# A change to a kernel

A Trainium2 kernel in raw Bass. Each change is traced through the code before it is run; then its result is given, and at the end why.

## The inputs

From the reference program:

~~~python
D_MODEL = 1024
BATCH = 1
SEQ = 512
DEPTH = 1
SSD_EXPAND = 2
D_INNER = SSD_EXPAND * D_MODEL
SSD_HEAD_DIM = 64
SSD_HEADS = D_INNER // SSD_HEAD_DIM
SSD_GROUPS = 8
SSD_STATE = 128
SSD_CONV = 5
SSD_CHUNK = 128
CONV_DIM = D_INNER + 2 * SSD_GROUPS * SSD_STATE
ATTN_HEAD_DIM = 64
ATTN_Q_HEADS = D_MODEL // ATTN_HEAD_DIM
ATTN_KV_HEADS = 4
ATTN_WIDTH = ATTN_Q_HEADS * ATTN_HEAD_DIM
KV_WIDTH = ATTN_KV_HEADS * ATTN_HEAD_DIM
WINDOW = 128
BLOCK = 128
N_BUCKETS = 32
MAX_DISTANCE = 128
D_FF = 4 * D_MODEL
EPS = 1e-6
IN_SPLITS = (D_INNER, CONV_DIM, 2 * SSD_HEADS, ATTN_WIDTH, KV_WIDTH, KV_WIDTH, 2 * D_MODEL)
N_IN = sum(IN_SPLITS)
DEPTH_2 = 2
N_A_LAYERS = DEPTH_2 // 2
N_B_LAYERS = DEPTH_2 - N_A_LAYERS
CHUNK = 128
A_WIDTH = 2 * D_MODEL
A_GROUPS = 8
A_GROUP_CH = A_WIDTH // A_GROUPS
HEAD_DIM = 64
N_Q_HEADS = D_MODEL // HEAD_DIM
N_KV_HEADS = 4
Q_PER_KV = N_Q_HEADS // N_KV_HEADS
B_WIDTH = N_Q_HEADS * HEAD_DIM
KV_WIDTH_2 = N_KV_HEADS * HEAD_DIM
def setup_inputs(seed=0):
    out = dict(first_inputs(seed))
    for name, value in second_inputs(seed + 1).items():
        if name != "x":
            out[name + "_2"] = value
    return out
def setup_inputs(seed=0):
    import zlib
    import numpy as np
    out = dict(_drawn_inputs(seed))
    spreads = {}
    factors = {'attn_sink': 8.0, 'a_ln_g_2': 3.626, 'a_ln_b_2': 8.0}
    for name, (base, spread) in spreads.items():
        noise = np.random.default_rng([zlib.crc32(name.encode()), seed]).standard_normal(out[name].shape)
        drawn = base * np.exp(spread * noise) if base else spread * noise
        out[name] = __import__('jax').numpy.asarray(drawn.astype(out[name].dtype))
    for name, factor in factors.items():
        out[name] = (out[name] * factor).astype(out[name].dtype)
    return out
~~~

## The kernel

This version passes the check below. Parts that the changes do not touch are left out, as marked.

~~~python
from contextlib import ExitStack
import math
import numpy as np
import concourse.bass as bass
from concourse import mybir
F32 = mybir.dt.float32
FR = mybir.dt.float32r
ALU = mybir.AluOpType
ACT = mybir.ActivationFunctionType
AX = mybir.AxisListType
P = 128
TOK = 512
NT = TOK // P
DM = 1024
KT = DM // P
NCOL = 512
DI = 2048
G = 8
R = 4
HP = 64
GW = R * HP
NH = G * R
NQ = 16
EPS = 1e-6
NEG = -1.0e30
P_X0, P_Z, P_KV, P_SSD, P_QG, P_GA, P_AO, P_WO = 0, 2, 12, 13, 17, 21, 23, 25
P_MLP, P_V, P_UZ, P_A2O, P_KV2, P_QZ, P_BO, NPAN = 27, 43, 47, 55, 59, 60, 64, 66
O_X0, O_Z, O_KV, O_SSD, O_QG, O_GA, O_AO, O_WO = 0, 2, 12, 13, 15, 19, 21, 23
O_MLP, O_V, O_UZ, O_A2O, O_KV2, O_QZ, O_BO = 25, 37, 41, 49, 51, 52, 56
PC = {}
_n = 0
for _name, _w in (("pre_mix", 8), ("pre_mlp", 8), ("a_pre", 8), ("kv_norm", 8), ("b_pre", 8), ("ssd_norm", 16),
                  ("conv_w", 160), ("conv_b", 32), ("d_skip", 32), ("a_log", 64), ("dt_bias", 64),
                  ("sink1", 16), ("sink2", 16), ("b_s", 8)):
    PC[_name] = _n
    _n += _w
NPAR = _n
C_ID, C_U, C_L, C_SLOPE = 0, 128, 256, 384
NCONST = 400
class Chain:
    def __init__(self, eng, sem):
        self.eng, self.sem, self.n, self.i, self.n0, self.per = eng, sem, 0, None, 0, 0
    def __call__(self, ins):
        self.n += 1
        ins.then_inc(self.sem, 1)
        v = self.n if self.i is None else self.i * self.per + self.n
        self.eng.wait_ge(self.sem, v)
    def enter(self, i, per):
        self.i, self.per, self.n0 = i, per, self.n
    def leave(self, times):
        assert self.n - self.n0 == self.per, (self.n - self.n0, self.per)
        self.n, self.i = self.n0 + times * self.per, None
def two_blocks(nc, d, out):
    ctx = ExitStack()
    with ctx:
        map_start = (nc.sbuf_base + 31) // 32 * 32
        def at(name, offset, shape, dt=F32):
            return nc.alloc_sbuf_tensor_at(name, shape, dt, offset=map_start + offset)
        def sem(name):
            return ctx.enter_context(nc.semaphore(name))
        KB = 1024
        A0, B0, W0, RAW0, X0, R0, C0 = 0, 32 * KB, 96 * KB, 128 * KB, 144 * KB, 160 * KB, 198 * KB
        a_hi = at("a_hi", A0, [P, KT, TOK], FR)
        a_lo = at("a_lo", A0 + 16 * KB, [P, KT, TOK], FR)
        w_hi = at("w_hi", W0, [P, KT, NCOL], FR)
        w_lo = at("w_lo", W0 + 16 * KB, [P, KT, NCOL], FR)
        raw = at("raw", RAW0, [P, KT, NCOL])
        x_res = at("x_res", X0, [P, NT, DM])
        const = at("const", C0, [P, NCONST])
        par = at("par", C0 + 1600, [P, NPAR])
        c_at = C0 + 1600 + 4 * NPAR
        c_at = (c_at + 31) // 32 * 32
# ... lines 73 to 83 left out
        def col(name, i, n=1):
            return par[:, PC[name] + i:PC[name] + i + n]
        xn0 = at("xn0", B0, [P, NT, DM])
        junk0 = at("junk0", B0 + 16 * KB, [P, DM])
# ... lines 88 to 107 left out
        sq_t = at("sq_t", B0 + 62 * KB, [P, GW])
        u_raw = at("u_raw", R0 + 16 * KB, [P, 4, TOK])
        u_acc = at("u_acc", R0 + 24 * KB, [P, 4, TOK])
        e_buf = [at("e_buf0", R0 + 32 * KB, [P, TOK]), at("e_buf1", R0 + 34 * KB, [P, TOK])]
        off_t = at("off_t", R0 + 36 * KB, [P, 2, GW])
# ... lines 113 to 144 left out
        mb = [ctx.enter_context(nc.psum_tensor(f"main{m}", [P, 512], F32)) for m in range(4)]
        ab = [ctx.enter_context(nc.psum_tensor(f"aux{m}", [P, 512], F32)) for m in range(4)]
        cs_dram = nc.dram_tensor("cs_rows", (2, G, R, TOK), F32, kind="Internal").ap()
        rel_dram = nc.dram_tensor("rel_rows", (NQ, P * TOK), F32, kind="Internal").ap()
# ... lines 149 to 153 left out
        bank_free = sem("bank_free")
        def one_up(count):
            return count + 1
        def load_quarter(eng, p, q):
            if isinstance(p, int):
                src = d["w_stream"][p, q]
            else:
                src = d["w_stream"][bass.ds(p, 1), q].rearrange("o p n -> p (o n)")
            eng.dma_start(raw[:, 2 * q:2 * q + 2, :].rearrange("p k n -> p (k n)"), src) \
               .then_inc(raw_landed[q], 16)
        def make_hi(eng, p, k, first=False):
            if k % 2 == 0:
                eng.wait_ge(raw_landed[k // 2], (p + 1) * 16)
            if not first:
                eng.wait_ge(step_done, (p - 1) * 8 + k + 1)
            eng.activation(w_hi[:, k, :], raw[:, k, :], ACT.Copy).then_inc(hi_done, 1)
        def make_lo(eng, p, k):
            eng.wait_ge(hi_done, p * 8 + k + 1)
            eng.tensor_tensor(w_lo[:, k, :], raw[:, k, :], w_hi[:, k, :].bitcast(F32),
                              ALU.subtract).then_inc(lo_done, 1)
        def main_step(eng, p, k, act_hi, act_lo, feature_major, og, first=True, last=True, free_wait=True,
                      before=None, after=None):
            eng.wait_ge(lo_done, p * 8 + k + 1)
            for m in range(4):
                if first and k == 0 and free_wait:
                    eng.wait_ge(bank_free, (og - 1) * 4 + m + 1)
                if before is not None:
# ... lines 181 to 195 left out
        def wait_full(eng, p, og, m):
            if m < 3:
                eng.wait_ge(bank_full, og * 3 + m + 1)
            else:
                eng.wait_ge(step_done, p * 8 + 8)
# ... lines 201 to 207 left out
        dve_chain, act_chain = sem("dve_chain"), sem("act_chain")
        class NormOperand:
            def __init__(self, name, src, outs, tiles=KT, src_col=0, banks=(0, 1)):
                self.src, self.outs, self.tiles, self.src_col, self.banks = src, outs, tiles, src_col, banks
                self.turned, self.hi, self.ready = sem(name + "_turned"), sem(name + "_hi"), sem(name + "_ready")
            def pe(self, eng, ks=None):
                for k in ks if ks is not None else range(self.tiles):
                    b = ab[self.banks[k % 2]]
                    if k >= 2:
                        eng.wait_ge(self.ready, (k - 1) * len(self.outs))
                    for m in range(NT):
                        c = self.src_col + k * P
                        t = eng.transpose(b[:, m * P:m * P + P], self.src[:, m, c:c + P], ident)
                    t.then_inc(self.turned, 1)
            def act(self, eng, ks=None):
                for k in ks if ks is not None else range(self.tiles):
                    eng.wait_ge(self.turned, k + 1)
                    for gain, hi, lo in self.outs:
                        eng.activation(hi(k), ab[self.banks[k % 2]][:, :], ACT.Copy, scale=gain(k)).then_inc(self.hi, 1)
            def dve(self, eng, ks=None):
                for k in ks if ks is not None else range(self.tiles):
                    eng.wait_ge(self.hi, (k + 1) * len(self.outs))
                    for gain, hi, lo in self.outs:
                        eng.scalar_tensor_tensor(lo(k), ab[self.banks[k % 2]][:, :], gain(k), hi(k).bitcast(F32),
                                                 ALU.mult, ALU.subtract).then_inc(self.ready, 1)
        def to_a(gain):
            return (gain, lambda k: a_hi[:, k, :], lambda k: a_lo[:, k, :])
        def to_b(gain):
            return (gain, lambda k: b_hi[:, k, :], lambda k: b_lo[:, k, :])
        norm_sq, norm_ms, norm_rs, norm_xn = sem("norm_sq"), sem("norm_ms"), sem("norm_rs"), sem("norm_xn")
        class RowNorm:
            def __init__(self, i, dst, junk_t, s):
                self.i, self.dst, self.junk, self.s = i, dst, junk_t, s
            def act(self, eng, ready):
                for m in range(NT):
                    ready(eng, m)
                    if m:
                        eng.wait_ge(norm_sq, self.i * NT + m)
                    eng.activation(self.junk[:, :], x_res[:, m, :], ACT.Square,
                                   accum_out=small[:, self.s + m:self.s + m + 1]).then_inc(norm_sq, 1)
            def dve_ms(self, eng):
                eng.wait_ge(norm_sq, self.i * NT + NT)
                v = small[:, self.s:self.s + NT]
                eng.tensor_scalar(v, v, 1.0 / DM, EPS, ALU.mult, ALU.add).then_inc(norm_ms, 1)
            def pool(self, eng):
                eng.wait_ge(norm_ms, self.i + 1)
                v = small[:, self.s:self.s + NT]
                eng.tensor_tensor(v, v, minus_half.broadcast_to((P, NT)), ALU.pow).then_inc(norm_rs, 1)
            def dve_scale(self, eng):
                eng.wait_ge(norm_rs, self.i + 1)
                for m in range(NT):
                    eng.tensor_scalar(self.dst[:, m, :], x_res[:, m, :], small[:, self.s + m:self.s + m + 1], None,
                                      ALU.mult).then_inc(norm_xn, 1)
            def pe_wait(self, eng):
                eng.wait_ge(norm_xn, self.i * NT + NT)
        minus_half = small[:, 0:1]
        res_sq, res_ms, res_rs, res_new, res_gain = sem("res_sq"), sem("res_ms"), sem("res_rs"), sem("res_new"), sem("res_gain")
        class Residual:
            def __init__(self, i, pan, og, gain_row, s, out_panels=2):
                self.i, self.p, self.og, self.gain_row, self.s, self.np = i, pan, og, gain_row, s, out_panels
            def load_gain(self, eng):
                eng.dma_start(g_row[:, :], row_bcast(d[self.gain_row], 0, DM)).then_inc(res_gain, 16)
            def dve_take(self, eng, n, add=False, og=None, p=None):
                og = self.og + n if og is None else og
                p = self.p + (n + 1) * self.np - 1 if p is None else p
                for m in range(NT):
                    wait_full(eng, p, og, m)
                    f = fb[:, m, n * NCOL:(n + 1) * NCOL]
                    if add:
                        eng.tensor_tensor(f, f, mb[m][:, :], ALU.add).then_inc(bank_free, 1)
                    else:
                        eng.tensor_copy(f, mb[m][:, :]).then_inc(bank_free, 1)
            def act_sq(self, eng, n, og=None):
                og = self.og + n if og is None else og
                for m in range(NT):
                    i = n * NT + m
                    eng.wait_ge(bank_free, og * 4 + m + 1)
                    if i:
                        eng.wait_ge(res_sq, self.i * 2 * NT + i)
                    eng.activation(junk[:, 0:NCOL], fb[:, m, n * NCOL:(n + 1) * NCOL], ACT.Square,
                                   accum_out=small[:, self.s + i:self.s + i + 1]).then_inc(res_sq, 1)
            def dve_ms(self, eng, ch):
                eng.wait_ge(res_sq, (self.i + 1) * 2 * NT)
                v, w = small[:, self.s:self.s + NT], small[:, self.s + NT:self.s + 2 * NT]
                ch(eng.tensor_tensor(v, v, w, ALU.add))
                eng.tensor_scalar(v, v, 1.0 / DM, EPS, ALU.mult, ALU.add).then_inc(res_ms, 1)
            def pool(self, eng):
                eng.wait_ge(res_ms, self.i + 1)
                v = small[:, self.s:self.s + NT]
                eng.tensor_tensor(v, v, minus_half.broadcast_to((P, NT)), ALU.pow).then_inc(res_rs, 1)
            def dve_add(self, eng, ch):
                eng.wait_ge(res_rs, self.i + 1)
                eng.wait_ge(res_gain, 16 * (self.i + 1))
                for m in range(NT):
                    f = fb[:, m, :]
                    ch(eng.scalar_tensor_tensor(f, f, small[:, self.s + m:self.s + m + 1], g_row[:, :], ALU.mult, ALU.mult))
                    eng.tensor_tensor(x_res[:, m, :], x_res[:, m, :], f, ALU.add).then_inc(res_new, 1)
                eng.wait_ge(res_new, (self.i + 1) * NT)
            def wait_new(self, eng, m):
                eng.wait_ge(res_new, self.i * NT + m + 1)
        def row_bcast(ap, off, n):
            return bass.AP(ap.tensor, off, [[0, P], [1, n]])
        norm0 = RowNorm(0, xn0, junk0, 4)
        op0 = NormOperand("op0", xn0, [to_a(lambda k: col("pre_mix", k))])
        conv_done, silu_done = sem("conv_done"), sem("silu_done")
        turned = sem("turned")
        aux_free = [sem("aux2_free"), sem("aux3_free")]
        decay_landed = [sem(f"decay_landed{h}") for h in range(R)]
        xdt_done, xw_done, skip_done = sem("xdt_done"), sem("xw_done"), sem("skip_done")
        arg_done, decay_done, t_done = sem("arg_done"), sem("decay_done"), sem("t_done")
        states_full = sem("states_full")
        y_full, off_full, gated = sem("y_full"), sem("off_full"), sem("gated")
        y_sq, y_ms, y_rs, y_normed = sem("y_sq"), sem("y_ms"), sem("y_rs"), sem("y_normed")
        off_scaled = sem("off_scaled")
        op_y = NormOperand("op_y", y_all, [(lambda k: col("ssd_norm", k), lambda k: f_hi[:, k, :], lambda k: f_lo[:, k, :])], tiles=16)
        TILES = [2, 3, 0, 1]
        OFF = [(0, 1), (3, 0), (1, 0), (1, 1), (2, 0), (2, 1)]
        def load_decay(eng, g, r):
            if isinstance(g, int):
                src = bass.AP(cs_dram.tensor, (g * R + r) * TOK, [[0, P], [NH * TOK, 2], [1, TOK]])
            else:
                row = cs_dram[:, bass.ds(g, 1), r, :]
                src = bass.AP(row.tensor, row.offset, [[0, P], [NH * TOK, 2], [1, TOK]])
            eng.dma_start(dmat[r][:, :, :], src).then_inc(decay_landed[r], 16)
        def per_head(arr, c0, cn, dr, g):
            v = arr[:, c0:c0 + cn, dr * NH:dr * NH + NH]
            v = v[:, :, bass.ds(g * R, R)]
            return v.unsqueeze(3).broadcast_to((P, cn, R, HP))
        def y_group(g):
            return y_all[:, :, bass.ds(g * GW, GW)]
        def pe_turn(eng, g, part):
            bank = part % 2
            if not (isinstance(g, int) and part < 2):
                eng.wait_ge(aux_free[bank], g * 5 + part // 2)
            eng.wait_ge(silu_done, g * 4 + part + 1)
            b = ab[2 + bank]
            for c in range(NT):
                cs = slice(c * P, c * P + P)
                if part == 1:
                    x = eng.matmul(b[:, cs], u_acc[:, 2, cs], c_st[:, cs], start=True, stop=True)
                else:
                    x = eng.transpose(b[:, cs], u_acc[:, (2, None, 0, 1)[part], cs], ident)
            x.then_inc(turned, 1)
        def pe_states(eng, g, i):
            if i == 0:
                eng.wait_ge(xw_done, g * 2 + 2)
            eng.wait_ge(aux_free[i % 2], g * 5 + (2 + i // 2))
            for dr in range(2):
                c = i if dr == 0 else 3 - i
                x = eng.matmul(ab[2 + i % 2][:, dr * GW:(dr + 1) * GW], b_tok[:, c, :], xw[:, dr, c, :], start=True, stop=True)
            x.then_inc(states_full, 1)
        def pe_y(eng, g, r):
            eng.wait_ge(t_done, g * 4 + r + 1)
            for c in range(NT):
                for dr in range(2):
                    x = eng.matmul(ab[c // 2][:, (c % 2) * GW + r * HP:(c % 2) * GW + r * HP + HP],
                                   dmat[r][:, dr, c * P:c * P + P], xdt[:, dr, c, r * HP:r * HP + HP],
                                   start=(dr == 0), stop=(dr == 1))
            x.then_inc(y_full, 1)
        def pe_off(eng, g, i):
            bank = (i + 1) % 2
            if i == 0:
                eng.wait_ge(aux_free[0], g * 5 + 4)
            eng.wait_ge(aux_free[bank], g * 5 + (3, 4, 4)[i])
            for n in (2 * i, 2 * i + 1):
                c, dr = OFF[n]
                h = c - 1 if dr == 0 else 2 - c
                x = eng.matmul(ab[2 + bank][:, (n % 2) * GW:(n % 2) * GW + GW], c_st[:, c * P:c * P + P], hst[:, h, dr, :],
                               start=True, stop=True)
            x.then_inc(off_full, 1)
        v_turned, v_in, k_cur_in = sem("v_turned"), sem("v_in"), sem("k_cur_in")
        logits, biased, maxed = sem("logits"), sem("biased"), sem("maxed")
        exp_done, sink_exp, den_done = sem("exp_done"), sem("sink_exp"), sem("den_done")
        p_turned, p_in, values, att_out = sem("p_turned"), sem("p_in"), sem("values"), sem("att_out")
        class Attention:
            def __init__(self, i, width, o, sink):
                self.b, self.w, self.o, self.sink = 2 * i, width, o, sink
            def span(self, c):
                lo = max(c - 1, 0)
                hi = min(c + (1 if self.w == 384 else 0), NT - 1)
                return lo, hi - lo + 1, (lo - (c - 1)) * P
            def act_take_kv(self, eng, p, og):
                for m in range(4):
                    wait_full(eng, p, og, m)
                    dst = kt_sb[:, m, :] if m < 2 else vt_sb[:, m - 2, :]
                    eng.activation(dst, mb[m][:, :], ACT.Copy).then_inc(bank_free, 1)
            def pe_turn_v(self, eng, og):
                for j in range(2):
                    eng.wait_ge(bank_free, og * 4 + 3 + j)
                    for c in range(NT):
                        t = eng.transpose(ab[j][:, c * P:c * P + P], vt_sb[:, j, c * P:c * P + P], ident)
                    t.then_inc(v_turned, 1)
            def act_v(self, eng):
                for j in range(2):
                    eng.wait_ge(v_turned, self.b + j + 1)
                    eng.activation(v_sb[:, :, j * P:j * P + P], ab[j][:, :].rearrange("p (c n) -> p c n", c=NT),
                                   ACT.Copy).then_inc(v_in, 1)
            def act_take_q(self, eng, j, p, og):
                eng.wait_ge(logits, one_up(j * 32 + self.b * 32))
                eng.activation(k_cur[:, :], kt_sb[:, bass.ds(j, 1), :].rearrange("p o n -> p (o n)"), ACT.Copy).then_inc(k_cur_in, 1)
                for m in range(4):
                    wait_full(eng, p, og, m)
                    eng.activation(q_sb[:, m, :], mb[m][:, :], ACT.Copy, scale=0.125).then_inc(bank_free, 1)
            def pe_logits(self, eng, j, t, c, og):
                half, r = t // 4, t % 4
                if t == 0 and c == 0:
                    eng.wait_ge(bank_free, og * 4 + 4)
                    eng.wait_ge(k_cur_in, j + (self.b + 1))
# ... lines 416 to 424 left out
            def pe_turn_p(self, eng, j, t, c):
                n = j * 32 + (self.b * 32 + t * 4 + c)
                lo, nb, off = self.span(c)
                eng.wait_ge(exp_done, one_up(n + 1))
                eng.wait_ge(p_in, one_up(n))
                for b in range(nb):
                    x = eng.transpose(ab[2][:, b * P:b * P + P], pr[t % 2][:, c, off + b * P:off + b * P + P], ident)
                x.then_inc(p_turned, 1)
# ... lines 433 to 446 left out
            def dve_logits(self, eng, ch, j, t):
# ... lines 448 to 463 left out
                eng.wait_ge(exp_done, one_up(j * 32 + (self.b * 32 + t * 4)))
                eng.tensor_scalar(ng, mx, sk, -1.0, ALU.max, ALU.mult).then_inc(maxed, 1)
            def sink_col(self, j, t):
                return par[:, bass.ds(j * 8 + PC[self.sink] + t, 1)]
            def act_exp(self, eng, j, t):
# ... lines 469 to 471 left out
                sm = 36 + 4 * (t % 2)
                eng.wait_ge(den_done, one_up(j * 8 + (self.b * 8 + max(t - 1, 0))))
                eng.wait_ge(values, one_up(j * 32 + (self.b * 32 + max(t - 1, 0) * 4)))
                for c in range(NT):
                    eng.activation(pr[t % 2][:, c, 0:self.w], lg[:, c, 0:self.w], ACT.Exp,
# ... lines 477 to 480 left out
            def act_turned(self, eng, j, t):
                for c in range(NT):
                    n = j * 32 + (self.b * 32 + t * 4 + c)
                    lo, nb, off = self.span(c)
                    eng.wait_ge(p_turned, n + 1)
                    if not (t == 0 and c < 2):
                        eng.wait_ge(values, one_up(n - 1))
                    else:
                        eng.wait_ge(values, one_up(j * 32 + self.b * 32))
                    eng.activation(pt[c % 2][:, 0:nb * P], ab[2][:, 0:nb * P], ACT.Copy).then_inc(p_in, 1)
# ... lines 491 to 535 left out
        def ao(k):
            return a_hi[:, k, :], a_lo[:, k, :]
        def bo(k):
            return b_hi[:, k, :], b_lo[:, k, :]
        def y_dst(j, k, in_a, in_b):
            if isinstance(j, int):
                return in_a[:, (j - 2) * 4 + k, :]
            return in_b[:, bass.ds(j * 4 + k, 1), :].rearrange("p o t -> p (o t)")
        def rel_bias(j):
            v = rel_dram[bass.ds(j * 8, 8), :]
            return bass.AP(rel_dram.tensor, v.offset + 127, [[TOK - 1, P], [P * TOK, 8], [1, 384]])
        def gate_bias(j):
            v = d["b_gate"][bass.ds(j * NCOL, NCOL)]
            return bass.AP(v.tensor, v.offset, [[0, P], [1, NCOL]])
# ... lines 550 to 565 left out
        def _(pool):
# ... lines 567 to 575 left out
            with pool.Fori(0, P_Z + 1) as p:
                for k in range(KT):
                    make_lo(pool, p, k)
            def ssd_pool(gp, half):
                g = gp * 2 + half
                for dr in range(2):
# ... lines 582 to 621 left out
        def _(act):
            ch = Chain(act, act_chain)
            def hi(p, ks=range(KT), first=False):
                for k in ks:
                    make_hi(act, p, k, first)
            def load(dst, src, signal):
                act.dma_start(dst, src).then_inc(signal, 16)
            def load_bgate(i):
                load(bgate[:, :], row_bcast(d["b_gate"], i * NCOL, NCOL), bg_landed)
# ... lines 631 to 666 left out
            def take_x(p):
                for m in range(4):
                    wait_full(act, p, p, m)
                    act.activation(u_raw[:, m, :], mb[m][:, :], ACT.Copy).then_inc(bank_free, 1)
            def silu(g, n):
                m = TILES[n]
                act.wait_ge(conv_done, g * 4 + n + 1)
                act.activation(c_st[:, :] if m == 3 else u_acc[:, m, :], u_acc[:, m, :], ACT.Silu).then_inc(silu_done, 1)
            def take_turned(g, part):
                act.wait_ge(turned, g * 4 + part + 1)
                if part == 0:
                    act.activation(b_tok[:, :, :].rearrange("p c n -> p (c n)"), ab[2][:, :], ACT.Copy).then_inc(aux_free[0], 1)
                else:
                    t = part - 2
                    act.wait_ge(skip_done, g)
                    act.activation(x_tok[:, :, t * P:(t + 1) * P], ab[2 + t][:, :].rearrange("p (c n) -> p c n", c=NT), ACT.Copy).then_inc(aux_free[t], 1)
# ... lines 683 to 695 left out
            def ssd_act(gp, half):
                g = gp * 2 + half
                last = isinstance(gp, int) and half == 1
                def slots(a, b):
                    for s in range(a, b):
                        q = half * 12 + s
                        if isinstance(gp, int) and q >= 16:
                            break
                        make_hi(act, gp * 3 + (P_Z + 1 + q // 8), q % 8)
                def decay_exp(r):
                    act.wait_ge(arg_done, g * 4 + r + 1)
                    act.activation(e_buf[r % 2][:, :], e_buf[r % 2][:, :], ACT.Exp).then_inc(decay_done, 1)
                if half == 0:
                    take_x(gp * 3 + 1)
                decay_exp(0)
                decay_exp(1)
                slots(0, 4)
                if half == 1:
                    if last:
                        att1.act_take_kv(act, P_KV, O_KV)
                    else:
                        take_x(gp * 3 + (P_Z + 1))
                decay_exp(2)
                decay_exp(3)
                slots(4, 7)
                if not last:
                    for r in range(R):
                        act.wait_ge(y_full, g * 4 + (r + 1))
                        load_decay(act, g + 1, r)
                slots(7, 8)
                if half == 0:
                    for m in range(4):
                        wait_full(act, gp * 3 + P_Z, gp * 3 + O_Z, m)
                        act.activation(sz[:, m, :], mb[m][:, :], ACT.Silu).then_inc(bank_free, 1)
                if not last:
                    silu(g + 1, 0)
                    silu(g + 1, 1)
                    slots(8, 9)
                    silu(g + 1, 2)
                    silu(g + 1, 3)
                    slots(9, 10)
                    take_turned(g + 1, 0)
                    slots(10, 11)
                    take_turned(g + 1, 2)
                    slots(11, 12)
                    take_turned(g + 1, 3)
                act.wait_ge(gated, g + 1)
                for c in range(NT):
                    if c:
                        act.wait_ge(y_sq, g * 4 + c)
                    act.activation(sq_t[:, :], y_group(g)[:, c, :], ACT.Square,
                                   accum_out=ssq[:, bass.ds(g * NT + c, 1)]).then_inc(y_sq, 1)
            with act.Fori(0, 3) as gp:
                ssd_act(gp, 0)
                ssd_act(gp, 1)
            ssd_act(3, 0)
            ssd_act(3, 1)
            op_y.act(act, [0, 1])
            for k in range(14):
                hi(P_SSD + 1 + k // 8, [k % 8])
                op_y.act(act, [k + 2])
# ... lines 757 to 794 left out
            for k in range(KT):
                hi(P_AO + 2, [k])
                if k >= 3 and k < 7:
                    op_mix.act(act, [k - 3])
            op_mix.act(act, range(4, KT))
# ... lines 800 to 807 left out
            for h in range(2):
                base, ob = P_MLP + 8 * h, O_MLP + 6 * h
                hi(base + 1)
                with act.Fori(0, 4) as i:
# ... lines 812 to 815 left out
                    for m in range(4):
                        act.wait_ge(f_sq, i * 4 + (16 * h + m + 1))
                        act.activation(f_hi[:, bass.ds(i * 4 + m, 1), :].rearrange("p o t -> p (o t)"), relu[:, m, :], ACT.Copy).then_inc(f_act, 1)
                    for k in range(KT):
                        make_hi(act, i + (base + 2), k)
# ... lines 821 to 849 left out
            def take_u(j):
                for m in range(4):
                    wait_full(act, j * 2 + P_UZ, j * 2 + O_UZ, m)
                    act.wait_ge(sp_y, one_up(j * 4))
                    act.activation(gu[:, m, :], mb[m][:, :], ACT.Gelu_apprx_tanh).then_inc(bank_free, 1)
            def take_z(j):
                for m in range(4):
                    wait_full(act, j * 2 + (P_UZ + 1), j * 2 + (O_UZ + 1), m)
                    act.wait_ge(yt_turned, one_up(j * 4))
                    act.activation(sz2[:, m, :], mb[m][:, :], ACT.Silu).then_inc(bank_free, 1)
            def y_hi(j):
                for k in range(4):
                    act.wait_ge(yt_turned, one_up(j * 4 + k + 1))
                    dst = y_dst(j, k, a_hi, b_hi)
                    act.activation(dst, ab[k % 2][:, :], ACT.Copy).then_inc(yt_hi, 1)
# ... lines 865 to 897 left out
            with act.Fori(0, 2) as j:
# ... lines 899 to 907 left out
                for m in range(4):
                    act.wait_ge(bank_free, j * 8 + (4 * (O_QZ + 1) + m + 1))
                    act.wait_ge(z_gate, one_up(j * 4))
                    act.activation(gt[:, m, :], mix[:, m, bass.ds(j * NCOL, NCOL)], ACT.Tanh, scale=0.5).then_inc(z_tanh, 1)
            op_o2.act(act)
            act.wait_ge(z_gate, one_up(8))
# ... lines 914 to 918 left out
        def _(pe):
            def panel(p, og, operand, feature_major, ready=None, first=True, last=True, free_wait=True, aux=None, k_off=0):
                for k in range(KT):
                    if ready is not None:
                        pe.wait_ge(*ready(k))
                    h, l = operand(k + k_off)
                    main_step(pe, p, k, h, l, feature_major, og, first, last, free_wait)
                    if aux is not None:
                        aux(k)
            def turned_panel(op, p, og, operand, feature_major, per=1, last=True):
                op.pe(pe, [0, 1])
                panel(p, og, operand, feature_major, ready=lambda k: (op.ready, (k + 1) * per), last=last,
                      aux=lambda k: op.pe(pe, [k + 2]) if k + 2 < KT else None)
# ... lines 932 to 961 left out
            def turn_first(k):
                if k == 4:
                    pe.wait_ge(dt_dve, 4)
                    pe.wait_ge(rel_dve, 1)
                    pe.wait_ge(dt_act, 10)
                    pe_turn(pe, 0, 0)
                    pe_turn(pe, 0, 1)
                if k == 5:
                    pe_turn(pe, 0, 2)
                if k == 6:
                    pe_turn(pe, 0, 3)
            panel(1, 1, ao, True, aux=turn_first)
            def ssd_pe(gp, half):
                g = gp * 2 + half
                last = isinstance(gp, int) and half == 1
# ... lines 977 to 993 left out
            def fo(k):
                return f_hi[:, k, :], f_lo[:, k, :]
            def y_turn(k):
                pe.wait_ge(y_normed, k // 2 + 1)
                op_y.pe(pe, [k])
# ... lines 999 to 1002 left out
                    def under(k, n=n, kp=kp):
                        if n == 0 and 8 * kp + k + 2 < 16:
                            y_turn(8 * kp + k + 2)
                        if n == 1 and kp == 0 and k == 1:
                            att1.pe_turn_v(pe, O_KV)
# ... lines 1008 to 1014 left out
                    def before(m):
                        if t:
                            att.pe_turn_p(pe, j, t - 1, m)
                    def after(m):
                        if t:
                            att.pe_values(pe, j, t - 1, m)
                        if m < 2:
                            att.pe_logits(pe, j, t, m + 2, og)
# ... lines 1023 to 1033 left out
            def turn_mix(k):
                if k == 3:
                    pe.wait_ge(ao_mul, 4)
                if k >= 3 and k < 7:
                    op_mix.pe(pe, [k - 3])
# ... lines 1039 to 1061 left out
            def pe_spatial(j):
                pe.wait_ge(v_norm, NT)
                pe.wait_ge(ws_masked, j + 1)
                pe.wait_ge(yt_ready, one_up(j * 4))
                for c in range(NT):
                    pe.wait_ge(sp_y, one_up(j * 4))
                    for g2 in range(2):
                        x = pe.matmul(ab[c][:, g2 * GW:(g2 + 1) * GW], ws_cur[:, g2, :], vv[:, c, bass.ds(j * NCOL + g2 * GW, GW)],
                                      start=True, stop=True)
                    x.then_inc(sp_full, 1)
            def pe_y_turn(j):
                pe.wait_ge(sp_y, one_up(j * 4 + 4))
                for k in range(4):
                    if k >= 2:
                        pe.wait_ge(yt_ready, one_up(j * 4 + k - 1))
                    for c in range(NT):
                        x = pe.transpose(ab[k % 2][:, c * P:c * P + P], sz2[:, c, k * P:k * P + P], ident)
                    x.then_inc(yt_turned, 1)
# ... lines 1080 to 1087 left out
            def aux_last(k):
                if k == 1:
                    pe_spatial(3)
                if k == 4:
                    pe_y_turn(3)
            for n in range(2):
                for kp in range(2):
                    panel(P_A2O + 2 * n + kp, O_A2O + n, ao if kp else bo, False, first=(kp == 0), last=(kp == 1),
                          ready=(lambda k, kp=kp: (yt_ready, one_up(8 * kp + k + 1))), aux=aux_last if (n, kp) == (0, 0) else None)
            norm3.pe_wait(pe)
            turned_panel(op3, P_KV2, O_KV2, bo, True, per=2)
            att2.pe_turn_v(pe, O_KV2)
            with pe.Fori(0, 2) as j:
# ... lines 1101 to 1106 left out
        def _(dve):
# ... lines 1108 to 1112 left out
            t = [x[:, :, :] for x in sp_t]
            bias = par[:, PC["dt_bias"]:PC["dt_bias"] + 64].unsqueeze(1).broadcast_to((P, NT, 64))
            dve.wait_ge(dt_pe, 2)
            ch(dve.tensor_tensor(t[0], ab[3][:, 0:256].rearrange("p (c h) -> p c h", h=64), bias, ALU.add))
            dve.scalar_tensor_tensor(t[1], t[0], -1.0, t[0], ALU.mult, ALU.max).then_inc(dt_dve, 1)
            dve.wait_ge(dt_act, 3)
            ch(dve.tensor_scalar(t[3], t[2], 2.0, None, ALU.add))
            ch(dve.reciprocal(t[3], t[3]))
            ch(dve.tensor_tensor(t[2], t[2], t[3], ALU.mult))
            ch(dve.tensor_tensor(t[3], t[2], t[2], ALU.mult))
            ch(dve.tensor_scalar(t[4], t[3], 1.0 / 15, None, ALU.mult))
            for n in (13, 11, 9, 7, 5, 3):
                ch(dve.scalar_tensor_tensor(t[4], t[4], 1.0 / n, t[3], ALU.add, ALU.mult))
            ch(dve.scalar_tensor_tensor(t[4], t[4], 1.0, t[2], ALU.add, ALU.mult))
            ch(dve.tensor_scalar(t[4], t[4], 2.0, None, ALU.mult))
            ch(dve.scalar_tensor_tensor(dt_sb[:, :, :], t[0], 0.0, t[4], ALU.max, ALU.add))
            a_row = sp_t[7][:, 0, :].unsqueeze(1).broadcast_to((P, NT, 64))
            dve.scalar_tensor_tensor(t[5], dt_sb[:, :, :], -1.0, a_row, ALU.mult, ALU.mult).then_inc(dt_dve, 1)
            dve.wait_ge(dt_act, 9)
            dve.tensor_tensor(t[6], ab[0][:, 0:256].rearrange("p (c h) -> p c h", h=64), cs_sb[:, :, :], ALU.subtract).then_inc(dt_dve, 1)
            dve.wait_ge(dt_pe, 4)
            dve.tensor_copy(cst_sb[:, :], ab[2][0:64, :]).then_inc(dt_dve, 1)
            dve.wait_ge(rel_pe, 1)
            dve.tensor_copy(rel_row[:, :], ab[3][0:NQ, :]).then_inc(rel_dve, 1)
            def conv(g, taken):
                for n, m in enumerate(TILES):
                    dve.wait_ge(bank_free, taken + (m + 1))
                    u, acc = u_raw[:, m, :], u_acc[:, m, :]
                    def tap(k):
                        return par[:, bass.ds(g * 20 + (PC["conv_w"] + m * 5 + k), 1)]
                    ch(dve.tensor_scalar(acc, u, tap(2), par[:, bass.ds(g * 4 + (PC["conv_b"] + m), 1)], ALU.mult, ALU.add))
                    for k in (0, 1, 3, 4):
                        s = k - 2
                        o0, o1_, i0 = max(0, -s), TOK - max(0, s), max(0, s)
                        ins = dve.scalar_tensor_tensor(acc[:, o0:o1_], u[:, i0:i0 + o1_ - o0], tap(k), acc[:, o0:o1_], ALU.mult, ALU.add)
                        if k == 4:
                            ins.then_inc(conv_done, 1)
                        else:
                            ch(ins)
            def mask_cb(g):
                dve.wait_ge(turned, g * 4 + 2)
                for dr, mask in enumerate((mask_u, mask_l)):
                    i = dve.tensor_tensor(cb_m[:, dr, :].rearrange("p (c l) -> p c l", c=NT), ab[3][:, :].rearrange("p (c l) -> p c l", c=NT),
                                          mask.unsqueeze(1).broadcast_to((P, NT, P)), ALU.mult)
                    if dr:
                        i.then_inc(aux_free[1], 1)
                    else:
                        ch(i)
            conv(0, 0)
            mask_cb(0)
            def ssd_group(gp, half):
                g = gp * 2 + half
                last = isinstance(gp, int) and half == 1
                def decay(r):
                    dm = dmat[r][:, :, :].rearrange("p a (c l) -> p a c l", c=NT)
                    dve.wait_ge(decay_landed[r], g * 16 + 16)
                    for dr in range(2):
                        cs = cs_sb[:, :, bass.ds(g * R + (dr * NH + r), 1)].broadcast_to((P, NT, P))
                        ch(dve.tensor_tensor(dm[:, dr], dm[:, dr], cs, ALU.subtract))
                    dve.tensor_tensor(e_buf[r % 2][:, :], dmat[r][:, 0, :], dmat[r][:, 1, :], ALU.min).then_inc(arg_done, 1)
                def weigh(r):
                    dve.wait_ge(decay_done, g * 4 + r + 1)
                    dve.tensor_tensor(dmat[r][:, :, :], cb_m[:, :, :], e_buf[r % 2][:, :].unsqueeze(1).broadcast_to((P, 2, TOK)), ALU.mult).then_inc(t_done, 1)
                def take_states(i):
                    dve.wait_ge(states_full, g * 3 + (i + 1))
                    bank = ab[2 + i % 2]
                    h = hst[:, i]
                    if i == 0:
                        dve.tensor_copy(h.rearrange("p a n -> p (a n)"), bank[:, :]).then_inc(aux_free[0], 1)
                        dve.wait_ge(aux_free[0], g * 5 + 3)
                        return
                    dd = dec[:, i - 1, :, bass.ds(g * R, R)].unsqueeze(3).broadcast_to((P, 2, R, HP))
                    ch(dve.tensor_tensor(h.rearrange("p a (r q) -> p a r q", r=R), hst[:, i - 1].rearrange("p a (r q) -> p a r q", r=R), dd, ALU.mult))
                    h = h.rearrange("p a n -> p (a n)")
                    dve.tensor_tensor(h, h, bank[:, :], ALU.add).then_inc(aux_free[i % 2], 1)
                    dve.wait_ge(aux_free[i % 2], g * 5 + (3 + i // 2))
                def take_off(i):
                    bank = (i + 1) % 2
                    dve.wait_ge(off_full, g * 3 + (i + 1))
                    for n in (2 * i, 2 * i + 1):
                        c, dr = OFF[n]
                        b = ab[2 + bank][:, (n % 2) * GW:(n % 2) * GW + GW].rearrange("p (r q) -> p r q", r=R)
                        ec = e_cs[:, c, bass.ds(g * R + dr * NH, R)].unsqueeze(2).broadcast_to((P, R, HP))
                        ins = dve.tensor_tensor(off_t[:, n % 2, :].rearrange("p (r q) -> p r q", r=R), b, ec, ALU.mult)
                        if n % 2:
                            ins.then_inc(aux_free[bank], 1)
                            dve.wait_ge(aux_free[bank], g * 5 + (4, 5, 5)[i])
                        else:
                            ch(ins)
                    if i == 0:
                        dve.wait_ge(skip_done, g + 1)
                    for n in (2 * i, 2 * i + 1):
                        y = y_group(g)[:, OFF[n][0], :]
                        ch(dve.tensor_tensor(y, y, off_t[:, n % 2, :], ALU.add))
                dve.wait_ge(aux_free[0], g * 5 + 2)
                dve.wait_ge(aux_free[1], g * 5 + 2)
                for dr in range(2):
                    dve.tensor_tensor(xdt[:, dr].rearrange("p c (r q) -> p c r q", r=R), x_tok[:, :, :].rearrange("p c (r q) -> p c r q", r=R),
                                      per_head(dt_sb, 0, NT, dr, g), ALU.mult).then_inc(xdt_done, 1)
                decay(0)
                decay(1)
                weigh(0)
                weigh(1)
                decay(2)
                decay(3)
                take_states(0)
                take_states(1)
                weigh(2)
                weigh(3)
                take_states(2)
                for i in range(3):
                    take_off(i)
                if not last:
                    conv(g + 1, gp * 12 + (4, 12)[half])
                for t2 in range(2):
                    if t2 == 0:
                        dve.wait_ge(y_full, g * 4 + 4)
                    y2 = y_group(g)[:, 2 * t2:2 * t2 + 2, :]
                    ch(dve.tensor_tensor(y2, y2, ab[t2][:, :].rearrange("p (c n) -> p c n", c=2), ALU.add))
                dve.wait_ge(bank_free, gp * 12 + (4 * O_Z + 4))
                dve.tensor_tensor(y_group(g), y_group(g), sz[:, :, half * GW:(half + 1) * GW], ALU.mult).then_inc(gated, 1)
                if not last:
                    mask_cb(g + 1)
            per = len(TILES) * 4 + 1 + 2 * R + 2 + 3 + 6 + 2
            with dve.Fori(0, 3) as gp:
                ch.enter(gp, 2 * per)
                ssd_group(gp, 0)
                ssd_group(gp, 1)
                ch.leave(3)
            ssd_group(3, 0)
            ssd_group(3, 1)
            dve.wait_ge(y_sq, 4 * G)
            dve.tensor_scalar(ssq[:, :], ssq[:, :], 1.0 / GW, EPS, ALU.mult, ALU.add).then_inc(y_ms, 1)
            dve.wait_ge(y_rs, 1)
            for g in range(G):
                y = y_all[:, :, g * GW:(g + 1) * GW]
                f = ssq[:, g * NT:(g + 1) * NT].unsqueeze(2).broadcast_to((P, NT, GW))
                dve.tensor_tensor(y, y, f, ALU.mult).then_inc(y_normed, 1)
# ... lines 1251 to 1260 left out
            with dve.Fori(0, 2) as j:
# ... lines 1262 to 1272 left out
                for m in range(NT):
                    dve.wait_ge(g_tanh, j * 4 + m + 1)
                    y = mix[:, m, bass.ds(j * NCOL, NCOL)]
                    ch(dve.scalar_tensor_tensor(y, gt[:, m, :], 1.0, y, ALU.add, ALU.mult))
                ch.leave(2)
# ... lines 1278 to 1338 left out
            def spatial(j):
                dve.wait_ge(sp_full, one_up(j * 4))
                dve.tensor_tensor(ws_cur[:, :, :], wsT[:, bass.ds(j * 2, 2), :], mask_u.unsqueeze(1).broadcast_to((P, 2, P)), ALU.mult).then_inc(ws_masked, 1)
                for c in range(NT):
                    dve.wait_ge(sp_full, one_up(j * 4 + c + 1))
                    for g2 in range(2):
                        u = gu[:, c, g2 * GW:(g2 + 1) * GW]
                        ch(dve.scalar_tensor_tensor(u, ab[c][:, g2 * GW:(g2 + 1) * GW], par[:, bass.ds(j * 2 + (PC["b_s"] + g2), 1)], u, ALU.add, ALU.mult))
                    dve.wait_ge(bank_free, j * 8 + (4 * (O_UZ + 1) + c + 1))
                    dve.tensor_tensor(sz2[:, c, :], sz2[:, c, :], gu[:, c, :], ALU.mult).then_inc(sp_y, 1)
            def y_lo(j):
                for k in range(4):
                    dve.wait_ge(yt_hi, j * 4 + k + 1)
                    dve.tensor_tensor(y_dst(j, k, a_lo, b_lo), ab[k % 2][:, :], y_dst(j, k, a_hi, b_hi).bitcast(F32), ALU.subtract).then_inc(yt_ready, 1)
# ... lines 1353 to 1370 left out
            with dve.Fori(0, 2) as j:
# ... lines 1372 to 1377 left out
                for m in range(NT):
                    wait_full(dve, j * 2 + (P_QZ + 1), j * 2 + (O_QZ + 1), m)
                    dve.tensor_copy(mix[:, m, bass.ds(j * NCOL, NCOL)], mb[m][:, :]).then_inc(bank_free, 1)
                for m in range(NT):
                    dve.wait_ge(z_tanh, j * 4 + m + 1)
# ... lines 1383 to 1391 left out
def rel_onehot():
    rel = np.arange(TOK) - 255
    n = np.abs(rel)
    large = 8 + (np.log(np.maximum(n, 1).astype(np.float32) / np.float32(8)) / np.float32(math.log(16)) * np.float32(8)).astype(np.int32)
    bucket = np.where(rel > 0, 16, 0) + np.where(n < 8, n, np.minimum(large, 15))
    hot = np.zeros((33, TOK), np.float32)
    for t in range(TOK):
        hot[bucket[t] if n[t] <= 128 else 32, t] = 1.0
    return hot
def shape_constants():
    c = np.zeros((P, NCONST), np.float32)
    i = np.arange(P)
    c[:, C_ID:C_ID + P] = np.eye(P)
    c[:, C_U:C_U + P] = i[:, None] <= i[None, :]
    c[:, C_L:C_L + P] = i[:, None] >= i[None, :]
    c[:, C_SLOPE:C_SLOPE + NQ] = [-(2.0 ** (-8.0 * (h + 1) / NQ)) for h in range(NQ)]
    dd = P + i[:, None] - np.arange(256)[None, :]
    dist = np.where((dd >= 0) & (dd < P), dd, 1e33).astype(np.float32)
    return c, dist
# ... lines 1411 to 1413 left out
    def add(m, rows=0):
        m = m[rows:rows + DM]
        panels.append(m.reshape(4, 2, P, NCOL).transpose(0, 2, 1, 3).reshape(4, P, 2 * NCOL))
    def q_cols(m, j):
        cut = lambda h: m[:, h * HP:(h + 1) * HP]
        return np.concatenate([cut((2 * j + half) * 4 + r) for r in range(4) for half in range(2)], axis=1)
    def col(m, i, n=NCOL):
        return m[:, i:i + n]
    def x_panel(g):
        add(np.concatenate([col(win, 2048 + g * 256, 256), col(win, 4096 + g * P, P), col(win, 5120 + g * P, P)], axis=1))
# ... lines 1424 to 1467 left out
    par = np.zeros((P, NPAR), np.float32)
    def put(name, v):
        par[:, PC[name]:PC[name] + v.shape[1]] = v
# ... lines 1471 to 1483 left out
def kernel(**inputs):
# ... lines 1485 to 1498 left out
    d = {k: nc.dram_tensor(k + "_in", v.shape, F32, kind="ExternalInput").ap() for k, v in arrays.items()}
    out = nc.dram_tensor("out", (1, TOK, DM), F32, kind="ExternalOutput").ap()
# ... lines 1501 to 1504 left out
~~~

## The check

Each version is built for the chip and then run in the instruction-level simulator with its race detector on. The run must end, and the outputs must be finite and agree with the reference within bounds. A version can fail by a data race, a semaphore race, a deadlock, NaN or inf, wrong values, a read of memory that it has not written, or a refusal by the build. The simulator fills memory that was never written with NaN and refuses most reads of bytes that still belong to an earlier tile.

## Change 1, to the kernel above

~~~diff
--- before.py
+++ after.py
@@ -44,6 +44,12 @@
         self.n += 1
         ins.then_inc(self.sem, 1)
         v = self.n if self.i is None else self.i * self.per + self.n
+        self.eng.wait_ge(self.sem, v)
+    def count(self, ins):
+        self.n += 1
+        ins.then_inc(self.sem, 1)
+    def wait(self, but):
+        v = self.n - but if self.i is None else self.i * self.per + (self.n - but)
         self.eng.wait_ge(self.sem, v)
     def enter(self, i, per):
         self.i, self.per, self.n0 = i, per, self.n
@@ -729,6 +735,7 @@
                         act.activation(sz[:, m, :], mb[m][:, :], ACT.Silu).then_inc(bank_free, 1)
                 if not last:
                     silu(g + 1, 0)
+                    act.wait_ge(off_full, g * 3 + 3)
                     silu(g + 1, 1)
                     slots(8, 9)
                     silu(g + 1, 2)
@@ -1134,21 +1141,25 @@
             dve.tensor_copy(cst_sb[:, :], ab[2][0:64, :]).then_inc(dt_dve, 1)
             dve.wait_ge(rel_pe, 1)
             dve.tensor_copy(rel_row[:, :], ab[3][0:NQ, :]).then_inc(rel_dve, 1)
-            def conv(g, taken):
-                for n, m in enumerate(TILES):
-                    dve.wait_ge(bank_free, taken + (m + 1))
-                    u, acc = u_raw[:, m, :], u_acc[:, m, :]
-                    def tap(k):
-                        return par[:, bass.ds(g * 20 + (PC["conv_w"] + m * 5 + k), 1)]
-                    ch(dve.tensor_scalar(acc, u, tap(2), par[:, bass.ds(g * 4 + (PC["conv_b"] + m), 1)], ALU.mult, ALU.add))
-                    for k in (0, 1, 3, 4):
-                        s = k - 2
-                        o0, o1_, i0 = max(0, -s), TOK - max(0, s), max(0, s)
-                        ins = dve.scalar_tensor_tensor(acc[:, o0:o1_], u[:, i0:i0 + o1_ - o0], tap(k), acc[:, o0:o1_], ALU.mult, ALU.add)
+            def conv(g, taken, pair):
+                def tap(m, k):
+                    return par[:, bass.ds(g * 20 + (PC["conv_w"] + m * 5 + k), 1)]
+                two = TILES[2 * pair:2 * pair + 2]
+                dve.wait_ge(bank_free, taken + (max(two) + 1))
+                for m in two:
+                    ch.count(dve.tensor_scalar(u_acc[:, m, :], u_raw[:, m, :], tap(m, 2), par[:, bass.ds(g * 4 + (PC["conv_b"] + m), 1)],
+                                               ALU.mult, ALU.add))
+                for k in (0, 1, 3, 4):
+                    s = k - 2
+                    o0, o1_, i0 = max(0, -s), TOK - max(0, s), max(0, s)
+                    for m in two:
+                        ch.wait(0 if k == 4 and m == two[1] else 1)
+                        acc = u_acc[:, m, o0:o1_]
+                        ins = dve.scalar_tensor_tensor(acc, u_raw[:, m, i0:i0 + o1_ - o0], tap(m, k), acc, ALU.mult, ALU.add)
                         if k == 4:
                             ins.then_inc(conv_done, 1)
                         else:
-                            ch(ins)
+                            ch.count(ins)
             def mask_cb(g):
                 dve.wait_ge(turned, g * 4 + 2)
                 for dr, mask in enumerate((mask_u, mask_l)):
@@ -1158,7 +1169,8 @@
                         i.then_inc(aux_free[1], 1)
                     else:
                         ch(i)
-            conv(0, 0)
+            conv(0, 0, 0)
+            conv(0, 0, 1)
             mask_cb(0)
             def ssd_group(gp, half):
                 g = gp * 2 + half
@@ -1220,10 +1232,12 @@
                 weigh(2)
                 weigh(3)
                 take_states(2)
+                if not last:
+                    conv(g + 1, gp * 12 + (4, 12)[half], 0)
                 for i in range(3):
                     take_off(i)
                 if not last:
-                    conv(g + 1, gp * 12 + (4, 12)[half])
+                    conv(g + 1, gp * 12 + (4, 12)[half], 1)
                 for t2 in range(2):
                     if t2 == 0:
                         dve.wait_ge(y_full, g * 4 + 4)
~~~

### Trace

1. The hunks, in order.
 - `Chain` gains `count` (increment `dve_chain`, no wait) and `wait(but)` (wait for `n - but`). `__call__` is unchanged.
 - `ssd_act`: `act.wait_ge(off_full, g * 3 + 3)` is added between `silu(g + 1, 0)` and `silu(g + 1, 1)`.
 - `conv` takes `pair`. It handles two tiles of `TILES = [2, 3, 0, 1]`, with taps interleaved between them. It touches `u_raw`, `u_acc`, `bank_free`, `conv_done` and `dve_chain`.
 - The prologue calls both pairs, then `mask_cb(0)`.
 - `ssd_group`: pair 0 (tiles 2 and 3) of group g+1 moves ahead of the three `take_off` calls. Pair 1 stays after them.

2. Does `wait(1)` cover the read-after-write on the accumulator? Take n = N on entry to pair 0.
 - The two `tensor_scalar` instructions become N+1 (tile 2) and N+2 (tile 3).
 - k=0: tile 2 waits N+1 and becomes N+3. Tile 3 waits (N+3)-1 = N+2 and becomes N+4.
 - k=1: tile 2 waits N+3 and becomes N+5. Tile 3 waits N+4 and becomes N+6.
 - k=3: waits N+5 and N+6, giving N+7 and N+8.
 - k=4: tile 2 waits (N+8)-1 = N+7, its own k=3. It increments `conv_done` and leaves n at N+8. Tile 3 must therefore wait for N+8, and `wait(0 if k == 4 and m == two[1] else 1)` gives exactly that.
 
 Each instruction waits for its own tile's previous step. Two increments may be outstanding, but both come from the Vector engine. The Trainium skill describes its queue as strict FIFO, so value N+1 means the first of the two. The unawaited neighbour writes the other tile, which is disjoint. By the end N+8 has been awaited, so no chained write is left open.

3. Does the loop count still match? `per` has `len(TILES) * 4` = 16 for the convolution. A pair counts 2 + 3*2 = 8, and two pairs make 16. The remaining terms (1 + 8 + 2 + 3 + 6 + 2) belong to unchanged calls. The assert in `leave` holds. Inside `Fori`, `wait` computes `i * per + (n - but)`, the same form as `__call__`, so trips 0, 1 and 2 shift by 2*per alike. The trailing groups 6 and 7 run with `i` None and `n` advanced by three trips.

4. Does `conv_done` still identify the tile? `silu(g, n)` waits `g*4+n+1` for `TILES[n]`. Pair 0 increments for tile 2, then tile 3. Pair 1 increments for tile 0, then tile 1. The order matches n = 0 to 3.

5. Is `u_raw` filled when the earlier pair 0 reads it? The wait is `taken + max(two)+1`: taken+4 for pair 0, taken+2 for pair 1. In group 0, taken is 4, so the value is 8, reached by `take_x(1)` at the start of half 0. In group 1 it is 12+4 = 16, after Z's four (9 to 12) and `take_x(3)`'s four. In group 5 (gp=2) it is 24+16 = 40. Pair 1's smaller wait follows pair 0 in the same stream. Closed.

6. Can that earlier wait deadlock? In half 1, ScalarE runs `take_x` before `decay_exp(2)`. VectorE has already passed `weigh(2)`, which waits `decay_done >= g*4+3`, the result of `decay_exp(2)`. The four `bank_free` increments therefore precede the moved wait. In half 0 `take_x` comes before `decay_exp(0)`. No new cycle forms there.

7. Who still needs group g's `u_acc` tiles 2 and 3 when pair 0 overwrites them? Tile 2 is read by `pe_turn` parts 0 and 1. Tile 3 is read by `silu(g, 1)`, which writes `c_st`. `mask_cb(g)` on VectorE waited `turned >= g*4+2`, covering both parts, and part 1 waited `silu_done >= g*4+2`. All these reads are complete, as is the in-place Silu write to tile 2. Tiles 0 and 1 are rewritten by pair 1 after the group's opening waits `aux_free >= g*5+2`, which stand for `take_turned` parts 2 and 3. Among the printed offsets, `u_acc` spans R0+24K to R0+32K, `e_buf` begins at R0+32K and `off_t` at R0+36K, so the new overlap in time with `off_t` is no overlap in space. Other allocations are left out.

8. Is `c_st` overwritten while `pe_off` of group g reads it? Formerly tile 3's convolution followed `take_off(2)`, which waited for `off_full`. That protection goes away with the move, because `conv_done (g+1)*4+2` can now fire before any `pe_off`. ScalarE's added wait restores it: three `pe_off` calls per group give 3 for g=0, 12 for g=3 and 21 for g=6, equal to `g*3+3`. Each increment rides on the last matmul, and matmuls complete in program order, as the Trainium skill states. The wait stands before `silu(g + 1, 1)`, the writer. `silu(g + 1, 0)` runs without it, but writes only `u_acc` tile 2, covered in step 7.

9. Can ScalarE's new wait hang? `pe_off(g, 2)` needs `aux_free[1] >= g*5+4`, from `take_off(0)`, plus any main-panel steps before it in `ssd_pe`, which is partly left out. Before the change `silu(g + 1, 0)` already waited for a convolution behind `take_off(2)`, so slot 8 and everything later on ScalarE already came after `off_full = 3g+3`. ScalarE's work before the new wait is a superset of what it had issued before that point. VectorE's `take_off` needs `skip_done`, whose pool code is partly left out, but neither side of that dependency changed. No cycle appears.

10. Do earlier turns clobber aux banks? `pe_turn(g+1, 0)` waits `aux_free[0] >= 5(g+1)`. The increments are turn 0, turn 2, states 0, states 2 and off 1, so the fifth is `take_off(1)`. Part 1 waits `aux_free[1] >= 5(g+1)`: mask, turn 3, states 1, off 0, off 2. Bank 3 is therefore drained. `b_tok` is rewritten only after `turned`, behind group g's state matmuls on TensorE.

11. Can the next `take_x` overwrite `u_raw` during a convolution read? ScalarE passes all four `silu(g + 1, n)`, hence `conv_done 4(g+1)+4`, before the next group's `take_x`. In the prologue the pairs raise the same four increments before the same `mask_cb(0)`. In the last half `last` suppresses both convolution calls and the new wait, so nothing waits for an absent producer.

12. The operand forms are unchanged: [P, n] slices in SBUF with a [P, 1] scalar at a dynamic column. No allocation is added. The riskiest new access is the early Silu into `c_st`, closed by `act.wait_ge(off_full, g * 3 + 3)`. The next riskiest is the k=4 step of the second tile, closed by `wait(0)`. No printed line leaves a fault, so the forecast is a pass, with some doubt over unseen aliases and `ssd_pool`.

Verdict before the run: it passes the check (chance of passing: 92 in 100).

### Result

The version failed with a data race.

~~~text
PsumBankConflict: PSUM bank conflict (core 0): PE WRITE(aux2) and the earlier DVE READ(aux2) both use PSUM bank 6, partitions 0-31, and nothing orders them: the earlier instruction is DVE instruction #454 and engine PE is only synchronized with DVE instructions through #450.
Prior Instruction I-12527 : DVE TensorTensor wait:S[dve_chain]>=282 out=[dt.float32@off_t_101_set+256:[[512, 128], [1, 256]]] in=[dt.float32@aux2_set+256:[[512, 128], [1, 256]], dt.float32@e_cs_59_set+120:[[256, 128], [1, 4], [0, 64]]] op=AluOpType.mult  update:S[aux2_free]++1
Current Instruction I-4986 :  PE Matmult wait:S[silu_done]>=29 out=[dt.float32@aux2_set:[[512, 128], [1, 128]]] in=[dt.float32@const_55_set:[[400, 128], [1, 128]], dt.float32@u_acc_98_set+1024:[[2048, 128], [1, 128]]] start_tensor_calc=True stop_tensor_calc=True is_transpose=True tile_size=(128, 128) tile_position=(0, 0) 
~~~

## Trying a fix

The current instruction is `pe_turn(7, 0)`: its wait is `silu_done>=29`, which is 7*4+0+1, and it writes `aux2`. The earlier one, DVE #454, is the second product of group 6's `take_off(1)`; it reads `aux2` from column 256 and raises `aux2_free`. TensorE is synchronized only through #450, the second product of `take_off(0)`, awaited by `pe_off(6, 2)`. Step 10 credits the turn with a wait for `aux_free[0] >= 35`, but in the unrolled tail `g` is the int 7, so `isinstance(g, int) and part < 2` skips it. The skip suits only group 0. Formerly the convolution came after all `take_off` calls, so `silu_done` implied the drain; moving pair 0 ahead removed that. Parts 0 and 1 of group 7 need their bank waits, as in the loop.

~~~diff
--- before.py
+++ after.py
@@ -344,5 +344,5 @@
         def pe_turn(eng, g, part):
             bank = part % 2
-            if not (isinstance(g, int) and part < 2):
+            if not (isinstance(g, int) and g == 0 and part < 2):
                 eng.wait_ge(aux_free[bank], g * 5 + part // 2)
             eng.wait_ge(silu_done, g * 4 + part + 1)
~~~

Group 7 now waits for 35 on both aux semaphores. For `aux2` the fifth increment of group 6 is `take_off(1)`, for `aux3` it is `take_off(2)`, so both banks are drained. Group 0 keeps its skip. The loop groups already run with these waits, and the needed `pe_off` calls likely precede the turn in the partly hidden `ssd_pe`, so a deadlock is unlikely. A second fault in the tail or later remains possible. Chance of passing: 93 in 100.

The patched version passed the check.

The run confirms that the patched guard orders group 7's first two turns behind the bank reads and that the check finds no further fault; the patched version was not run on a chip. The patch cures the fault and keeps all of change 1. It gives up only a start of those turns before `take_off(1)` and `take_off(2)`, which the loop's turns do not have either. The `aux3` half was not tested alone.

## Why change 1 failed

The deciding rule is in the Trainium skill's page on PSUM: guard PSUM with semaphores by bank and quadrant, not by address. Before the change, `silu(7, 0)` needed a `conv_done` raised only after `take_off(2)`, which ordered both turns behind both reads although the guard already left the waits out.

On a chip the results could be wrong: that page measures a TensorE write against a VectorE read of one bank and quadrant as `PSUM_COLLISION`, with wrong read data. Even without overlap in a cycle, the transpose could replace products not yet read.

The trace in hindsight. Step 10 went wrong. It said "`pe_turn(g+1, 0)` waits `aux_free[0] >= 5(g+1)`" and that part 1 waits likewise, without evaluating the printed condition around that wait for the tail. Its increment count was right, and the patched version makes its sentence true for group 7.

The added `off_full >= 21` does not help: it shows that the `pe_off` matmuls finished, not that VectorE read their banks, and it stands after `silu(g + 1, 0)`. Part 1 of group 7 had the same gap on aux3: its `silu_done >= 30` implies `off_full >= 21` but not `take_off(2)`. That second conflict is not in the message; the patched guard closes it too.

Step 3 singled out the trailing groups 6 and 7, which run outside the loop, but only for the count in `Chain`; it did not note that their group numbers are Python integers. Step 7 asked who still reads `u_acc`; the same question for the aux banks needed the guard. Step 12's "No printed line leaves a fault" is false.

To carry over. When a producer is moved ahead of PSUM reads that its completion used to order indirectly, evaluate each remaining bank wait, guard included, for the prologue, a loop trip and every unrolled tail group. A wait that the matmuls are complete does not show that the bank has been read.
